# A change to a kernel

A Trainium2 kernel in Tile. Each change is traced through the code before it is run; then its result is given, and at the end why.

## The inputs

From the reference program:

~~~python
D_MODEL = 1024
BATCH = 1
SEQ = 512
DEPTH = 1
SSD_EXPAND = 2
D_INNER = SSD_EXPAND * D_MODEL
SSD_HEAD_DIM = 64
SSD_HEADS = D_INNER // SSD_HEAD_DIM
SSD_GROUPS = 8
SSD_STATE = 128
SSD_CONV = 5
SSD_CHUNK = 128
CONV_DIM = D_INNER + 2 * SSD_GROUPS * SSD_STATE
ATTN_HEAD_DIM = 64
ATTN_Q_HEADS = D_MODEL // ATTN_HEAD_DIM
ATTN_KV_HEADS = 4
ATTN_WIDTH = ATTN_Q_HEADS * ATTN_HEAD_DIM
KV_WIDTH = ATTN_KV_HEADS * ATTN_HEAD_DIM
WINDOW = 128
BLOCK = 128
N_BUCKETS = 32
MAX_DISTANCE = 128
D_FF = 4 * D_MODEL
EPS = 1e-6
IN_SPLITS = (D_INNER, CONV_DIM, 2 * SSD_HEADS, ATTN_WIDTH, KV_WIDTH, KV_WIDTH, 2 * D_MODEL)
N_IN = sum(IN_SPLITS)
kernel_name = 'hybrid_ssd_swa_encoder'
_drawn_inputs = setup_inputs
def setup_inputs(seed: int = 0) -> dict:
    key = jax.random.key(seed)
    ks = jax.random.split(key, 24)
    f32 = jnp.float32
    nrm = lambda k, shape, s: jax.random.normal(k, shape, f32) * s
    gain = lambda k, shape: 1.0 + 0.05 * jax.random.normal(k, shape, f32)
    dt0 = jnp.exp(jax.random.uniform(ks[10], (DEPTH, 2, SSD_HEADS), f32, math.log(1e-3), math.log(1e-1)))
    return {
        'x': jax.random.normal(ks[0], (BATCH, SEQ, D_MODEL), f32),
        'pre_mix_norm': gain(ks[1], (DEPTH, D_MODEL)),
        'w_in': nrm(ks[2], (DEPTH, D_MODEL, N_IN), D_MODEL ** -0.5),
        'b_gate': nrm(ks[3], (DEPTH, 2 * D_MODEL), 0.1),
        'conv_w': nrm(ks[4], (DEPTH, SSD_CONV, 1, CONV_DIM), SSD_CONV ** -0.5),
        'conv_b': nrm(ks[5], (DEPTH, CONV_DIM), 0.02),
        'dt_bias': dt0 + jnp.log(-jnp.expm1(-dt0)),
        'a_log': jnp.log(jax.random.uniform(ks[6], (DEPTH, 2, SSD_HEADS), f32, 1.0, 16.0)),
        'd_skip': gain(ks[7], (DEPTH, SSD_HEADS)),
        'ssd_norm': gain(ks[8], (DEPTH, D_INNER)),
        'w_ssd_out': nrm(ks[9], (DEPTH, D_INNER, D_MODEL), D_INNER ** -0.5),
        'attn_sink': nrm(ks[11], (DEPTH, ATTN_Q_HEADS), 0.5),
        'rel_bias_table': nrm(ks[12], (N_BUCKETS, ATTN_Q_HEADS), 0.5),
        'w_attn_out': nrm(ks[13], (DEPTH, ATTN_WIDTH, D_MODEL), ATTN_WIDTH ** -0.5),
        'w_o': nrm(ks[14], (DEPTH, D_MODEL, D_MODEL), D_MODEL ** -0.5),
        'post_mix_norm': gain(ks[15], (DEPTH, D_MODEL)),
        'pre_mlp_norm': gain(ks[16], (DEPTH, D_MODEL)),
        'w_mlp_in': nrm(ks[17], (DEPTH, D_MODEL, D_FF), D_MODEL ** -0.5),
        'w_mlp_out': nrm(ks[18], (DEPTH, D_FF, D_MODEL), D_FF ** -0.5),
        'post_mlp_norm': gain(ks[19], (DEPTH, D_MODEL)),
    }
def setup_inputs(seed=0):
    import zlib
    import numpy as np
    out = dict(_drawn_inputs(seed))
    spreads = {}
    factors = {'d_skip': 3.011, 'attn_sink': 8.0, 'conv_b': 2.76}
    for name, (base, spread) in spreads.items():
        noise = np.random.default_rng([zlib.crc32(name.encode()), seed]).standard_normal(out[name].shape)
        drawn = base * np.exp(spread * noise) if base else spread * noise
        out[name] = __import__('jax').numpy.asarray(drawn.astype(out[name].dtype))
    for name, factor in factors.items():
        out[name] = (out[name] * factor).astype(out[name].dtype)
    return out
~~~

## The kernel

This version passes the check below. Parts that the changes do not touch are left out, as marked.

~~~python
import math
from collections import deque
from contextlib import ExitStack
import numpy as np
import concourse.bass as bass
import concourse.tile as tile
from concourse import mybir
F32 = mybir.dt.float32
F32R = mybir.dt.float32r
AF = mybir.ActivationFunctionType
ALU = mybir.AluOpType
AX = mybir.AxisListType
PSUM = bass.MemoryType.PSUM
DRAM = bass.MemoryType.DRAM
S, D = 512, 1024
NT = 4
EPS = 1e-6
NEG = -1.0e30
C_Z, C_X, C_B, C_C, C_DT = 0, 2048, 4096, 5120, 6144
C_Q, C_K, C_V, C_GS, C_GA = 6208, 7232, 7488, 7744, 8768
CHUNKS = (1, 0, 2, 3)
ORDER = "xxBCzz"
SLOTS, RAW, SPL, PP, AHEAD, SPARE = 73, 3, 3, 3, 4, 6
LO_MIX = "vp"
LO_DOWN = "p", "p", "p", "vp"
WARM = 6
JOIN = (0, 2, 4, 6)
DEFER, DEFER_BY = (3, 5), 9
WARM2 = 0
EARLY = 30000
NORM2 = 1, 0, 1
LO_V = "pvpvpvpv"
SCAN = dict(load=3, weigh=(-2, -0.5), states=(0, 1), prep=(0, 1.5, 3, 4.5), outs=(2.5, 5.5), rms=9, finish=12,
            x_flip=2, b_flip=2)
LAST = dict(SCAN, prep=(0, 1, 3, 4), outs=(2.5, 5.5), rms=8, finish=10)
HEADS = dict(scores=0, flip=2, values=3.5)
FETCH, STAGE = 2, 1
BUCKET_STARTS = (1, 2, 3, 4, 5, 6, 7, 8, 12, 16, 23, 32, 46, 64, 91)
def host_constants():
    i = np.arange(128)
    cst = np.zeros((128, 512), np.float32)
    cst[:, 0:128] = i[:, None] == i[None, :]
    cst[:, 128:256] = i[:, None] <= i[None, :]
    cst[:, 256:384] = i[:, None] >= i[None, :]
    cst[:, 384:512] = 1.0
    rel = np.arange(512) - 255
# ... lines 47 to 52 left out
class Slots:
    def __init__(self, pool, n, tags):
        self.pool, self.free, self.slot, self.n, self.tags = pool, deque(range(n)), {}, 0, tags
    def get(self, name, shape=(128, 512), dtype=F32):
        s = self.free.popleft()
        self.n += 1
        t = self.pool.tile(list(shape), dtype, tag=f"s{s}", name=f"{name}_{self.n}", bufs=1)
        self.tags[t.tensor.name] = f"s{s}", 1
        self.slot[id(t)] = (s, t)
        return t
    def put(self, *tiles):
        for t in tiles:
            self.free.append(self.slot.pop(id(t))[0])
class Planner:
    HOLD = 4000
    OVERLAP = {"ACT": 95, "DVE": 78, "POOL": 37, "PE": 0, "SP": 0}
    AFTER = {"ACT": 35, "DVE": 34, "POOL": 80, "PE": 53, "SP": 60}
    def __init__(self, instructions, tags, held=()):
# ... lines 71 to 74 left out
        self.depend()
        last = None
        for n, i in enumerate(self.ins):
            if self.eng[n] == "PE":
                last = n
# ... lines 80 to 82 left out
        self.cost = [self.duration(n) for n in range(len(self.ins))]
        self.kind = [self.matmul_kind(n) if e == "PE" else None for n, e in enumerate(self.eng)]
    def matmul_kind(self, n):
        i = self.ins[n]
        outs, ins = self.operands(i.outs), self.operands(i.ins)
        return ins[0].dtype == F32R, i.tile_size[1] == 64 and outs[0].ap[0][1] == 64
    @staticmethod
    def change(a, b):
        t = 0 if a is None or a[1] == b[1] else 190 if b[1] else 147
        return t + (87 if a is not None and b[0] and not a[0] else 0)
    def next_matmul(self, some, ready, t, kind):
        now = sorted(n for n in some if ready[n] <= t)
        first = now[0]
        if kind is None or self.kind[first] == kind:
            return first
        same = [n for n in now if self.kind[n] == kind]
        if not kind[0]:
            other = [n for n in now if not self.kind[n][0]]
            return (same or other or now)[0]
        held = lambda n: ready[n] + (0 if t < EARLY else 2 if self.ins[n].is_transpose else 1) * self.HOLD
        return same[0] if same and min(held(n) for n in now if self.kind[n] != kind) > t else first
    @staticmethod
    def operands(aps):
        return [b for a in aps if (b := getattr(a, "bass_ap", None)) is not None]
    @staticmethod
    def region(ap):
# ... lines 109 to 223 left out
    COLD, LEAD, TAIL = 5600, 1000, 1300
    def transfer(self, n):
        dst, src = self.operands(self.ins[n].outs)[0], self.operands(self.ins[n].ins)[0]
        size = 4 * math.prod(d[1] for d in dst.ap)
        rows = {"rrow": 70, "csT": 120, "csE": 100, "in_w_in": 270, "in_w_mlp_in": 270, "in_w_ssd_out": 270, "in_w_attn_out": 270}
        return size / rows.get(src.tensor.name.rsplit("_", 1)[0].rstrip("01234567") if src.tensor.name.startswith(("cs", "rrow")) else src.tensor.name, 100 if size < 2 ** 17 else 310)
# ... lines 230 to 242 left out
        for _ in self.ins:
# ... lines 244 to 294 left out
class Quantum:
    def __init__(self, chunks, run, release=None):
        self.chunks, self.run = chunks, run
        self.release = len(chunks) if release is None else release
class Trunk:
    def __init__(self, ctx, tc, ins, out, dbg=None):
# ... lines 301 to 304 left out
        pool = lambda name, **kw: ctx.enter_context(tc.tile_pool(name=name, bufs=1, **kw))
# ... lines 306 to 316 left out
    def name(self, s):
        self.n += 1
        return f"{s}_{self.n}"
    def show(self, key, ap):
        if key in self.dbg:
            self.nc.sync.dma_start(self.dbg[key], ap)
    def bank(self, tag, shape=(128, 512)):
        bufs = {"pp": PP, "ps": 8 - PP}[tag]
        t = self.pm.tile([128, 512], F32, tag=tag, name=self.name(tag), bufs=bufs)
        self.tags[t.tensor.name] = tag, bufs
        return t
    def const(self, name, shape, dtype=F32):
        return self.cp.tile(list(shape), dtype, tag=name, name=name)
    def tmp(self, tag, shape, bufs=2, dtype=F32):
        t = self.cp.tile(list(shape), dtype, tag=tag, name=self.name(tag), bufs=bufs)
        self.tags[t.tensor.name] = tag, bufs
        return t
    def bcast_row(self, dst, dram, n, off=0):
        src = bass.AP(tensor=dram.tensor, offset=dram.offset + off, ap=[[0, 128], [1, n]])
        self.nc.sync.dma_start(dst, src)
    def rsqrt_mean(self, out, ssq, n, eps=EPS):
        nc = self.nc
        if ssq.shape[-1] > out.shape[-1]:
            nc.gpsimd.tensor_tensor(out, ssq[:, 0:1], ssq[:, 1:2], op=ALU.add)
            ssq = out
        nc.gpsimd.tensor_scalar(out, ssq, 1.0 / n, eps, op0=ALU.mult, op1=ALU.add)
        w = out.shape[-1]
        nc.gpsimd.tensor_tensor(out, out, self.mhalf[:, 0:1].to_broadcast([128, w]), op=ALU.pow)
    def mm(self, out, lhsT, rhs, start, stop, more=False):
        self.nc.tensor.matmul(out, lhsT, rhs, start=start, stop=stop, skip_group_check=more)
    def tr(self, out, src):
        n = src.shape[0]
        self.nc.tensor.transpose(out, src, self.ident[:n, :n])
    def mm3(self, ps, a, b, first, last, more=False):
        self.mm(ps, a[0], b[0], first, False, more)
        self.mm(ps, a[0], b[1], False, False, more)
        self.mm(ps, a[1], b[0], False, last, more)
    def split(self, hi, lo, src, scale=None):
        nc = self.nc
        if scale is None:
            nc.scalar.copy(hi, src)
            nc.vector.tensor_tensor(lo, src, hi.bitcast(F32), op=ALU.subtract)
        else:
            nc.scalar.activation(hi, src, AF.Copy, scale=scale)
            nc.vector.scalar_tensor_tensor(lo, src, scale, hi.bitcast(F32), op0=ALU.mult, op1=ALU.subtract)
    def split_by(self, hi, lo, src, g):
        self.nc.scalar.activation(hi, src, AF.Copy, scale=g)
        self.nc.vector.scalar_tensor_tensor(lo, src, g, hi.bitcast(F32), op0=ALU.mult, op1=ALU.subtract)
    def at(self, q, fn):
        self.acts.setdefault(max(q, self.now), []).append(fn)
    def later(self, d, fn):
        self.at(self.now + 1 + d, fn)
    def add(self, *quanta):
        self.quanta.extend(quanta)
    def weight_parts(self):
        hi = self.wp.tile([128, 1024], F32R, tag="wh", name=self.name("wh"), bufs=SPL)
        self.tags[hi.tensor.name] = "wh", SPL
        lo = self.wp.tile([128, 1024], F32R, tag="wl", name=self.name("wl"), bufs=SPL)
        self.tags[lo.tensor.name] = "wl", SPL
        return hi, lo
    def chunk_raw(self, i):
        if len(self.chunks[i]) == 2:
            self.chunks[i][0]()
            return
        src, kk, n, _ = self.chunks[i]
        raw = self.wp.tile([128, 1024], F32, tag="wr", name=self.name("wr"), bufs=RAW)
        self.tags[raw.tensor.name] = "wr", RAW
        self.raw[i] = raw[:, :kk * n]
        self.nc.sync.dma_start(raw[:, :kk * n].rearrange("p (k n) -> p k n", k=kk), src)
    def chunk_split(self, i):
# ... lines 387 to 389 left out
        _, kk, n, eng = self.chunks[i]
        raw = self.raw.pop(i)
        m = kk * n
        hi = self.wp.tile([128, 1024], F32R, tag="wh", name=self.name("wh"), bufs=SPL)
# ... lines 394 to 401 left out
        lo = self.wp.tile([128, 1024], F32R, tag="wl", name=self.name("wl"), bufs=SPL)
# ... lines 403 to 425 left out
    def chain(self):
        plan = Planner(self.nc.cur_bb.bb.instructions, self.tags, self.late)
        info = mybir.DependencyInfo(mybir.DependencyClass.NoSync, mybir.DependencyReason.DATA)
        for order in plan.plan().values():
            for a, b in zip(order, order[1:]):
                self.tc.add_manual_dep(plan.ins[b], plan.ins[a].name, info, reason="planned order")
    def emit(self, q):
        while q in self.acts:
            for fn in self.acts.pop(q):
                fn()
# ... lines 436 to 454 left out
        def run(parts):
            ps = self.bank("pp")
            a = act()
            for k in range(nk):
                wh, wl = parts[k // 8]
                self.mm3(ps, (wh[:, k % 8], wl[:, k % 8]), a[k], k == 0, k == nk - 1)
                if k == nk // 2 - 1:
                    self.emit(self.now + 0.5)
            done(ps)
        return Quantum(chunks, run)
    def start(self):
        nc = self.nc
        get, put = self.slots.get, self.slots.put
# ... lines 468 to 481 left out
        for _ in range(WARM):
            self.mm(dummy[:, :128], self.zero, self.zero, True, True)
        self.x0, self.wv = {}, []
        def load_x(t):
            self.x0[t] = [get("x") for _ in range(2)]
            for j in range(2):
                nc.sync.dma_start(self.x0[t][j], self.d_x[0, t * 128:(t + 1) * 128, j * 512:(j + 1) * 512])
        def load_v(k0, k1):
            w = self.wp.tile([128, 1024], F32, tag="wr", name=self.name("wr"), bufs=RAW)
            self.tags[w.tensor.name] = "wr", RAW
            w = w[:, :(k1 - k0) * 320].rearrange("p (k n) -> p k n", n=320)
            for a, b, c in ((0, 256, C_V), (256, 320, C_DT)):
                nc.sync.dma_start(w[:, :, a:b], self.d_w_in[k0 * 128:k1 * 128, c:c + b - a].rearrange("(k p) n -> p k n", p=128))
            for k in range(k0, k1):
                hi, lo = (get("wv", (128, 320), F32R) for _ in range(2))
                nc.scalar.copy(hi, w[:, k - k0])
                (nc.vector if LO_V[k] == "v" else nc.gpsimd).tensor_tensor(lo, w[:, k - k0], hi.bitcast(F32), op=ALU.subtract)
                self.wv.append((hi, lo))
# ... lines 500 to 508 left out
        for _ in range(WARM2):
# ... lines 510 to 520 left out
    def norm_x(self, t):
        nc = self.nc
        get, put = self.slots.get, self.slots.put
# ... lines 524 to 531 left out
        for j in range(2):
            nc.vector.scalar_tensor_tensor(junk[j], x[j], r, self.gb[j], op0=ALU.mult, op1=ALU.mult)
            ps = self.bank("ps")
            for k in range(4):
                self.tr(ps[:, k * 128:(k + 1) * 128], junk[j][:, k * 128:(k + 1) * 128])
# ... lines 537 to 541 left out
    def later_constants(self):
        cst = self.const("cst", [128, 384])
        self.U, self.L, self.ones = (cst[:, i * 128:(i + 1) * 128] for i in range(3))
        self.UL = cst[:, :256].rearrange("p (d s) -> p d s", d=2)
        self.nc.sync.dma_start(cst, self.d_cst[:, 128:])
    def transpose_split(self, src, name, tag="ps"):
        ps = self.bank(tag)
        for t in range(NT):
            self.tr(ps[:, t * 128:(t + 1) * 128], src(t))
        hi, lo = self.slots.get(name, dtype=F32R), self.slots.get(name, dtype=F32R)
        self.split(hi, lo, ps)
        return hi, lo
    def scan_constants(self):
        nc = self.nc
        dsk = self.slots.get("dsk", (128, 32))
        self.bcast_row(dsk, self.d_d_skip, 32)
        self.dcol = self.const("dcol", [128, 16])
        for i in range(2):
            a = slice(i * 64, (i + 1) * 64)
            nc.vector.tensor_copy(self.dcol[a], dsk[a].rearrange("p (b u) -> p b u", u=2)[:, :, i])
        self.slots.put(dsk)
        self.ones_r = self.const("ones_r", [128, 128], F32R)
        nc.scalar.copy(self.ones_r, self.ones)
    def norm_rows(self, name):
        g = [self.slots.get(name) for _ in range(2)]
        for j in range(2):
            self.bcast_row(g[j], self.__dict__["d_" + name], 512, j * 512)
        return g
    def vectors(self):
        nc = self.nc
        get, put = self.slots.get, self.slots.put
# ... lines 573 to 580 left out
        self.cv = self.const("cv", [128, 232])
        ps = self.bank("ps")
        self.tr(ps[:, 0:112], v1[:112, :])
        self.tr(ps[:, 112:232], v2[:120, :])
        nc.scalar.activation(self.cv[:, :224], ps[:, :224], AF.Copy, scale=0.5)
        nc.scalar.copy(self.cv[:, 224:], ps[:, 224:232])
        put(v1, v2)
        self.wtap = lambda t, b: self.cv[:, t * 32 + b:t * 32 + b + 1]
# ... lines 589 to 592 left out
    def bias_rows(self):
        nc = self.nc
        get, put = self.slots.get, self.slots.put
        tab, hot = get("tab", (128, 16)), get("hot")
        nc.vector.memset(tab[32:33], NEG)
        nc.sync.dma_start(tab[:32], self.d_rel_bias_table)
        nc.sync.dma_start(hot[:33], self.d_hot)
        ps = self.bank("ps")
        self.mm(ps[:16, :], tab[:33], hot[:33], True, True)
        rows = get("rows")
        nc.vector.tensor_copy(rows[:16], ps[:16, :])
        self.brow = self.dp.tile([16, 512], F32, name="brow")
# ... lines 605 to 608 left out
    def v_quantum(self, some, after):
        nc = self.nc
        def run(_):
            ps = [self.bank("ps" if t else "pp") for t in some]
            for lowest in (False, True):
                for t, p in zip(some, ps):
                    tok = slice(t * 128, (t + 1) * 128)
                    for a, b in ((0, 1),) if lowest else ((0, 0), (1, 0)):
                        if (t, a, b) == ((some[0], 1, 0) if len(some) == 1 else NORM2):
                            for u in after:
                                self.norm_x(u)
                        for k in range(8):
                            self.mm(p[:, :320], self.h[k][a][:, tok], self.wv[k][b], a + b + k == 0, b == 1 and k == 7)
            for t, p in zip(some, ps):
                if t % 2 == 0:
                    self.V.append(self.slots.get("V", (128, 2, 256)))
                nc.scalar.copy(self.V[t // 2][:, t % 2], p[:, :256])
                nc.vector.tensor_tensor(self.dtv[:, t], p[:, 256:320], self.dt_bias[:, 0], op=ALU.add)
            if t == 3:
                for a in self.wv:
                    self.slots.put(*a)
                self.dt_math()
        return Quantum([], run)
    def dt_math(self):
        nc = self.nc
        get, put = self.slots.get, self.slots.put
        bias = self.dt_bias
        self.tables = [get("tables", (128, 2, 4, 64)) for _ in range(3)]
        self.ncs = self.tables[2][:, 0]
        self.dt, self.cs, self.dec, self.coef = (self.tables[i // 2][:, i % 2] for i in range(4))
        v = self.dtv
        e, r, s2, p, al = [get("dtw", (128, 4, 64)) for _ in range(5)]
        w = v, e, r, s2, p, al
        nc.scalar.activation(e, v, AF.Abs)
        nc.scalar.activation(e, e, AF.Exp, scale=-1.0)
        nc.vector.tensor_scalar(r, e, 2.0, None, op0=ALU.add)
        nc.vector.reciprocal(r, r)
        nc.vector.tensor_tensor(e, e, r, op=ALU.mult)
        nc.vector.tensor_tensor(s2, e, e, op=ALU.mult)
        nc.vector.tensor_scalar(p, s2, 1.0 / 19, None, op0=ALU.mult)
        for n in (17, 15, 13, 11, 9, 7, 5, 3):
            nc.vector.scalar_tensor_tensor(p, p, 1.0 / n, s2, op0=ALU.add, op1=ALU.mult)
        nc.vector.scalar_tensor_tensor(p, p, 1.0, e, op0=ALU.add, op1=ALU.mult)
        nc.vector.tensor_scalar(v, v, 0.0, None, op0=ALU.max)
        nc.vector.scalar_tensor_tensor(self.dt, p, 2.0, v, op0=ALU.mult, op1=ALU.add)
        nc.scalar.activation(bias[:, 1], bias[:, 1], AF.Exp)
        nc.vector.scalar_tensor_tensor(al, self.dt, -1.0, bias[:, 1].unsqueeze(1).to_broadcast([128, 4, 64]),
                                       op0=ALU.mult, op1=ALU.mult)
        def sums():
            pc = self.bank("ps")
            pc3 = pc[:, :256].rearrange("p (c h) -> p c h", c=4)
            self.mm(pc3[:, :, 0:32], self.U, al[:, :, 0:32], True, True)
            self.mm(pc3[:, :, 32:64], self.L, al[:, :, 32:64], True, True)
            pt = self.bank("ps")
            self.mm(pt[:, :256], self.ones, al, True, True)
            nc.vector.tensor_copy(self.cs, pc3)
            nc.vector.tensor_scalar(self.ncs, self.cs, -1.0, None, op0=ALU.mult)
            pt3 = pt[:, :256].rearrange("p (c h) -> p c h", c=4)
            nc.scalar.activation(self.dec, pt3, AF.Exp)
            nc.vector.tensor_tensor(self.coef, pt3, self.cs, op=ALU.subtract)
            nc.scalar.activation(self.coef, self.coef, AF.Exp)
            nc.vector.tensor_tensor(self.coef, self.coef, self.dt, op=ALU.mult)
            put(*w)
        def rows():
            px = self.bank("ps")
            for a in range(2):
                self.tr(px[:, a * 128:(a + 1) * 128], self.cs[:, 2 * a:2 * a + 2].rearrange("p c h -> p (c h)"))
            csr, cse = get("csr", (128, 256)), get("cse", (128, 256))
            nc.vector.tensor_copy(csr, px[:, :256])
            nc.scalar.activation(cse, px[:, :256], AF.Exp)
            self.csT = self.dp.tile([64, 512], F32, name="csT")
            self.csE = self.dp.tile([64, 512], F32, name="csE")
            for dst, src in ((self.csT, csr), (self.csE, cse)):
                for c in range(2):
                    nc.sync.dma_start(dst.rearrange("h (a c t) -> c h a t", a=2, c=2)[c],
                                      src[c * 64:(c + 1) * 64].rearrange("h (a t) -> h a t", a=2))
            put(csr, cse)
            self.show("dt", self.dt)
            self.show("cs", self.cs)
        self.later(5, sums)
        self.later(6, rows)
    def kv_quanta(self):
        nc = self.nc
        get = self.slots.get
        self.KH, self.KL, self.V = [], [], []
        def k_done(ps):
            for j in range(2):
                a = slice(j * 64, j * 64 + 64)
                b = slice(64 - j * 64, 128 - j * 64)
                KH, KL = get("KH", dtype=F32R), get("KL", dtype=F32R)
                nc.scalar.copy(KH[a], ps[a])
                nc.vector.tensor_tensor(KL[a], ps[a], KH[a].bitcast(F32), op=ALU.subtract)
                nc.scalar.copy(KH[b], ps[a])
                nc.scalar.copy(KL[b], KL[a].bitcast(F32))
                self.KH.append(KH)
                self.KL.append(KL)
        hh = lambda: self.h
        return [self.cm(self.d_w_in, C_K + 128 * i, hh, k_done) for i in range(2)]
    def backward(self, ap):
        return ap.rearrange("p (n t) -> p n t", t=128)[:, :, ::-1]
    def q_quantum(self, i):
        nc = self.nc
        blocks = lambda ap: ap.rearrange("p (n t) -> p n t", t=128)
        def done(ps):
            for u in range(2):
                a = slice(u * 64, u * 64 + 64)
                b = slice(64 - u * 64, 128 - u * 64)
                q = self.slots.get("Q", dtype=F32R)
                self.Q[2 * i + u] = q
                back = self.backward(ps[a])
                nc.scalar.activation(blocks(q[a]), back, AF.Copy, scale=0.125)
                nc.vector.scalar_tensor_tensor(blocks(q[b]), back, 0.125, blocks(q[a]).bitcast(F32), op0=ALU.mult, op1=ALU.subtract)
        return self.cm(self.d_w_in, C_Q + 128 * i, lambda: self.h, done)
    def attn_bias(self, h):
        bt = self.bt[h] = self.slots.get("bt", (128, 384))
        base = self.brow[h:h + 1]
        self.nc.sync.dma_start(bt, bass.AP(tensor=base.tensor, offset=base.offset, ap=[[1, 128], [1, 384]]))
    def attn_scores(self, h):
# ... lines 727 to 730 left out
        P = []
        for n in range(4):
            j0, j1 = (128 if n == 0 else 0), (256 if n == 3 else 384)
            k0, w = n * 128 - 128 + j0, j1 - j0
            ps = self.bank("ps")
            tok = slice(n * 128, (n + 1) * 128)
            self.mm(ps[:, :w], q[:, tok], self.KH[j][:, k0:k0 + w], True, False)
            self.mm(ps[:, :w], q[:, tok], self.KL[j][:, k0:k0 + w], False, True)
            p = self.slots.get("P", (128, 384))
            nc.vector.tensor_tensor_reduce(p[:, :w], ps[:, :w], bt[:, j0:j1], 1.0, self.sink[:, h:h + 1],
                                           ALU.add, ALU.max, mx[:, n:n + 1])
            P.append((p, w))
        self.slots.put(q, bt)
        if h % 4 == 3:
            self.slots.put(self.KH[j], self.KL[j])
        nc.vector.tensor_scalar(mx, mx, -1.0, None, op0=ALU.mult)
        for n in range(4):
            p, w = P[n]
            nc.scalar.activation(p[:, :w], p[:, :w], AF.Exp, bias=mx[:, n:n + 1], accum_out=sm[:, n:n + 1])
        nc.scalar.activation(es, mx, AF.Exp, bias=self.sink[:, h:h + 1])
        nc.vector.tensor_tensor(sm, sm, es, op=ALU.add)
        nc.vector.reciprocal(sm, sm)
        for n in range(4):
            p, w = P[n]
            nc.vector.tensor_scalar(p[:, :w], p[:, :w], sm[:, n:n + 1], None, op0=ALU.mult)
        self.P[h] = P
    def attn_flip(self, h):
        self.T[h] = []
        for n, (p, w) in enumerate(self.P.pop(h)):
            pt = self.bank("ps")
            for b in range(w // 128):
                self.tr(pt[:, b * 128:(b + 1) * 128], p[:, b * 128:(b + 1) * 128])
            self.slots.put(p)
            pT = self.slots.get("pT", (128, 384))
            (self.nc.vector.tensor_copy if n % 2 else self.nc.scalar.copy)(pT[:, :w], pt[:, :w])
            self.T[h].append((pT, w))
    def attn_values(self, k):
        T = [self.T.pop(2 * k + u) for u in range(2)]
        j = k // 2
        po = self.bank("ps")
        for n in range(4):
            nb = T[0][n][1] // 128
            for b in range(nb):
                blk = max(n - 1, 0) + b
                v = self.V[blk // 2][:, blk % 2, j * 64:(j + 1) * 64]
                for u in range(2):
                    self.mm(po[u * 64:(u + 1) * 64, n * 128:(n + 1) * 128], v, T[u][n][0][:, b * 128:(b + 1) * 128],
                            b == 0, b == nb - 1)
        for pT, _ in T[0] + T[1]:
            self.slots.put(pT)
# ... lines 781 to 786 left out
    def gate_quantum(self, m, dst):
        def done(ps):
            t = dst[m] = self.slots.get("gate")
            self.nc.scalar.activation(t, ps, AF.Tanh, bias=self.gbias(m), scale=0.5)
            if m >= 8:
                self.spill(m)
        return self.cm(self.d_w_in, C_GS + m * 128, lambda: self.h, done)
    def spill(self, m):
        t = self.gate.pop(m)
        self.nc.sync.dma_start(self.gd[(m - 8) * 128:(m - 7) * 128], t)
        self.slots.put(t)
    def fetch(self, m):
        t = self.gate[m] = self.slots.get("gate")
        self.nc.sync.dma_start(t, self.gd[(m - 8) * 128:(m - 7) * 128])
    def attn_out_quantum(self, m):
        def done(ps):
            t = self.gate[8 + m]
            self.nc.vector.scalar_tensor_tensor(t, t, 1.0, ps, op0=ALU.add, op1=ALU.mult)
            self.spill(8 + m)
            if m == 7:
                for hi, lo in self.at_:
                    self.slots.put(hi, lo)
        return self.cm(self.d_w_attn_out[0], m * 128, lambda: self.at_, done)
    def conv(self, u, ps, b):
        nc = self.nc
        nc.scalar.activation(u, ps, AF.Identity, scale=self.wtap(2, b), bias=self.cbias(b))
        for t in (0, 1, 3, 4):
            d = t - 2
            a, e = max(0, -d), S - max(0, d)
            nc.vector.scalar_tensor_tensor(u[:, a:e], ps[:, a + d:e + d], self.wtap(t, b), u[:, a:e],
                                           op0=ALU.mult, op1=ALU.add)
    def silu2(self, out, half, scale=1.0):
        th = self.slots.get("th")
        self.nc.scalar.activation(th, half, AF.Tanh, scale=scale)
        self.nc.vector.scalar_tensor_tensor(out, th, 1.0, half, op0=ALU.add, op1=ALU.mult)
        self.slots.put(th)
    def ssd_quanta(self, g):
        nc = self.nc
        get, put = self.slots.get, self.slots.put
# ... lines 826 to 842 left out
        def x_done(i):
            def done(ps):
                u = get("u")
                self.conv(u, ps, 2 * g + i)
                self.silu2(u, u)
                st["u"].append(u)
                if i == 1:
                    self.later(SCAN["x_flip"], x_flip)
            return done
        def b_flip():
            pt = self.bank("ps")
            for t in range(4):
                self.tr(pt[:, t * 128:(t + 1) * 128], st["B"][:, t * 128:(t + 1) * 128])
            st["bt"] = get("bt", dtype=F32R), get("bt", dtype=F32R)
            self.split(*st["bt"], pt)
        def bc_done(key, blk):
            def done(ps):
                u = get(key)
                self.conv(u, ps, blk)
                self.silu2(u, u)
                st[key] = u
                if key == "B":
                    self.later(SCAN["b_flip"], b_flip)
            return done
        def z_done(i):
            def done(ps):
                if i == 0:
                    st["z"] = [get("z", (128, 2, 2, 128)) for _ in range(2)]
                th = get("th")
                nc.scalar.activation(th, ps, AF.Tanh, scale=0.5)
                for j in range(2):
                    half = lambda ap: ap[:, j * 256:(j + 1) * 256].rearrange("p (c t) -> p c t", c=2)
                    nc.vector.scalar_tensor_tensor(st["z"][j][:, :, i], half(th), 1.0, half(ps), op0=ALU.add, op1=ALU.mult)
                put(th)
            return done
# ... lines 878 to 885 left out
    def ssd_steps(self, g):
        nc = self.nc
        get, put = self.slots.get, self.slots.put
        st = self.grp[g]
        hd = slice(4 * g, 4 * g + 4)
        v4 = lambda ap: ap.rearrange("p (h c) -> p h c", h=4)
        dirs = {0: (0,), 1: (0, 1), 2: (0, 1), 3: (1,)}
        cols = lambda ds: slice(ds[0] * 256, ds[-1] * 256 + 256)
        by_dir = lambda t, c: t[:, c, :].rearrange("p (d h) -> p d h", d=2)[:, :, hd]
        xs = lambda c: st["x"][c // 2][:, (c % 2) * 256:(c % 2 + 1) * 256]
        ch, ps = [{} for _ in range(4)], {}
        def weigh(cs):
            st.setdefault("xd", {})
            for c in cs:
                xd = get("xd")
                for d in dirs[c]:
                    nc.gpsimd.tensor_tensor(v4(xd[:, d * 256:(d + 1) * 256]), v4(xs(c)),
                                            by_dir(self.coef, c)[:, d].unsqueeze(2).to_broadcast([128, 4, 64]), op=ALU.mult)
                hi, lo = st["xd"][c] = get("xh", dtype=F32R), get("xl", dtype=F32R)
                sl = cols(dirs[c])
                nc.scalar.copy(hi[:, sl], xd[:, sl])
                nc.vector.tensor_tensor(lo[:, sl], xd[:, sl], hi[:, sl].bitcast(F32), op=ALU.subtract)
                put(xd)
        def state(c):
            xd, p = st["xd"].pop(c), self.bank("ps")
            sl, tok = cols(dirs[c]), slice(c * 128, (c + 1) * 128)
            self.mm3(p[:, sl], [b[:, tok] for b in st["bt"]], [x[:, sl] for x in xd], True, True)
            put(*xd)
            return p
        def states0():
            st["pv"] = [get("pv") for _ in range(3)]
            p = state(0)
            nc.scalar.copy(st["pv"][0][:, 0:256], p[:, 0:256])
            p = state(3)
            nc.scalar.copy(st["pv"][1][:, 256:512], p[:, 256:512])
        def states1():
            a, b, e = st["pv"]
            lo, hi = slice(0, 256), slice(256, 512)
            def carry(d, src, src_chunk, dst, part):
                sl = (lo, hi)[d]
                dec = by_dir(self.dec, src_chunk)[:, d].unsqueeze(2).to_broadcast([128, 4, 64])
                nc.gpsimd.tensor_tensor(v4(dst[:, sl]), v4(src[:, sl]), dec, op=ALU.mult)
                nc.vector.tensor_tensor(dst[:, sl], part[:, sl], dst[:, sl], op=ALU.add)
            p1, p2 = state(1), state(2)
            carry(0, a, 1, b, p1)
            carry(1, b, 2, a, p2)
            carry(0, b, 2, e, p2)
            carry(1, a, 1, e, p1)
            st["enter"] = [e, a, b, e]
        def load(c):
            def run():
                ch[c]["r"] = get("rf"), get("rb")
                for d, r in enumerate(ch[c]["r"]):
                    base = self.csT[32 * d + 4 * g:32 * d + 4 * g + 4, c * 128:(c + 1) * 128]
                    nc.sync.dma_start(v4(r), bass.AP(tensor=base.tensor, offset=base.offset, ap=[[0, 128], [512, 4], [1, 128]]))
                ch[c]["E"] = get("E", (128, 2, 2, 128))
                for d in dirs[3 - c]:
                    base = self.csE[32 * d + 4 * g:32 * d + 4 * g + 4, c * 128:(c + 1) * 128]
                    for i in range(2):
                        src = bass.AP(tensor=base.tensor, offset=base.offset + i * 512, ap=[[0, 64], [1024, 2], [1, 128]])
                        nc.sync.dma_start(ch[c]["E"][i * 64:(i + 1) * 64, d], src)
            return run
        def similar(j):
            pc, both = self.bank("ps"), get("cb", (128, 2, 2, 128))
            st["cb"] = both
            for u in range(2):
                tok = slice((2 * j + u) * 128, (2 * j + u + 1) * 128)
                self.mm(pc[:, u * 128:(u + 1) * 128], st["B"][:, tok], st["C"][:, tok], True, True)
            products = pc[:, :256].rearrange("p (u t) -> p u t", u=2).unsqueeze(2)
            nc.vector.tensor_tensor(both, products.to_broadcast([128, 2, 2, 128]),
                                    self.UL.unsqueeze(1).to_broadcast([128, 2, 2, 128]), op=ALU.mult)
        def prep(c):
            def run():
                rf, rb = ch[c]["r"]
                cb = st["cb"][:, c % 2]
                cs, ncs, dt = by_dir(self.cs, c), by_dir(self.ncs, c), by_dir(self.dt, c)
                m, n = get("m"), get("n")
                nc.gpsimd.tensor_tensor(v4(rb), v4(rb), cs[:, 1].unsqueeze(2).to_broadcast([128, 4, 128]), op=ALU.subtract)
                for h in range(4):
                    nc.scalar.activation(v4(rf)[:, h], v4(rf)[:, h], AF.Identity, bias=ncs[:, 0, h:h + 1])
                nc.vector.tensor_tensor(rf, rf, rb, op=ALU.min)
                nc.scalar.activation(rf, rf, AF.Exp)
                for h in range(4):
                    nc.scalar.activation(v4(n)[:, h], cb[:, 0], AF.Copy, scale=dt[:, 0, h:h + 1])
                    nc.scalar.activation(v4(m)[:, h], cb[:, 1], AF.Copy, scale=dt[:, 1, h:h + 1])
                nc.vector.tensor_tensor(m, m, n, op=ALU.add)
                nc.vector.tensor_tensor(m, m, rf, op=ALU.mult)
                put(rf, rb, n)
                if c in (0, 3):
                    put(st["cb"])
                ch[c]["m"] = m
            return run
        def cross(j):
            def run():
                cs = (1, 0) if j == 0 else (2, 3)
                yos = {}
                for c in cs:
                    yo = yos[c] = self.bank("ps").rearrange("p (d i t) -> p d i t", d=2, i=2)
                    for d in dirs[3 - c]:
                        for i in range(2):
                            S = st["enter"][c][:, d * 256 + i * 128:d * 256 + (i + 1) * 128]
                            self.mm(yo[:, d, i], S, st["C"][:, c * 128:(c + 1) * 128], True, True)
                for c in cs:
                    dd = slice(dirs[3 - c][0], dirs[3 - c][-1] + 1)
                    E = ch[c]["E"]
                    nc.vector.tensor_tensor(E[:, dd], yos[c][:, dd], E[:, dd], op=ALU.mult)
            return run
        def within(j):
            def run():
                cs = (1, 0) if j == 0 else (2, 3)
                w = st["w"][j]
                yd = self.bank("ps").rearrange("p (c i t) -> p c i t", c=2, i=2)
                for c in cs:
                    x, m = xs(c), ch[c]["m"]
                    for i in range(2):
                        for u in range(2):
                            h = 2 * i + u
                            self.mm(yd[u * 64:(u + 1) * 64, c % 2, i], x[:, h * 64:(h + 1) * 64], v4(m)[:, h], True, True)
                    put(m)
                nc.vector.tensor_tensor(w, yd, w, op=ALU.add)
            return run
        def total(j):
            def run():
                cs = (1, 0) if j == 0 else (2, 3)
                w = st["w"][j]
                for c in cs:
                    wc, E = w[:, c % 2], ch[c]["E"]
                    for d in dirs[3 - c]:
                        nc.gpsimd.tensor_tensor(wc, wc, E[:, d], op=ALU.add)
                    put(E)
            return run
        def gated(j):
            def run():
                cs = (1, 0) if j == 0 else (2, 3)
                w = st["w"][j]
                for c in cs:
                    wc = w[:, c % 2]
                    nc.gpsimd.tensor_tensor(wc, wc, st["z"][j][:, c % 2], op=ALU.mult)
                if "ssq" not in st:
                    st["ssq"] = get("ssq")
                sq = get("sq", (128, 2, 2, 128))
                nc.scalar.activation(sq, w, AF.Square)
                half = st["ssq"][:, j * 256:(j + 1) * 256].rearrange("p (c t) -> p c t", c=2)
                nc.gpsimd.tensor_tensor(half, sq[:, :, 0], sq[:, :, 1], op=ALU.add)
                put(sq)
                if j == 1:
                    put(*st["x"], *st["z"])
                    hi, lo = st["sq"] = get("sh", dtype=F32R), get("sl", dtype=F32R)
                    self.split(hi, lo, st["ssq"])
                    put(st["ssq"])
            return run
        def outs(j):
            def run():
                cross(j)()
                total(j)()
                if j == 1:
                    put(st["B"], st["C"], *st["bt"], *st["pv"])
                    if g not in DEFER:
                        inner()
            return run
        def inner():
            within(0)()
            within(1)()
            gated(0)()
            gated(1)()
        def rms():
            ps = self.bank("ps")
            for n, part in enumerate(st["sq"]):
                self.mm(ps, self.ones_r, part, n == 0, n == 1)
            r = st["rstd"] = get("rstd")
            nc.scalar.copy(r[:1], ps[:1])
            col = self.tmp("rcol", [128, 4], 2)
            row = self.dp.tile([2, 512], F32, name=f"rrow{g}")
# ... lines 1059 to 1079 left out
    def place_head(self, h, q):
        at = lambda d: round(2 * (q + d)) / 2
        self.at(at(-2), lambda: self.attn_bias(h))
        self.at(at(HEADS["scores"]), lambda: self.attn_scores(h))
        self.at(at(HEADS["flip"]), lambda: self.attn_flip(h))
        if h % 2:
            k = h // 2
            self.joined.append(k)
            if k not in JOIN:
                some, self.joined = self.joined, []
                self.at(at(HEADS["values"]), lambda: [self.attn_values(i) for i in some])
# ... lines 1091 to 1113 left out
    def split_y(self, k0, k1):
        nc = self.nc
        if k0 == 0:
            self.wy = self.wide()[1]
            self.slots.put(*self.tables)
        for k in range(k0, k1):
            hi, lo = self.wy[k - 6] if 6 <= k < 14 else self.twin("y")
            nc.scalar.copy(hi, self.yT[k])
            nc.vector.tensor_tensor(lo, self.yT[k], hi.bitcast(F32), op=ALU.subtract)
            self.slots.put(self.yT[k])
            self.ys.append((hi, lo))
    def ssd_out_done(self, ps, m):
        nc = self.nc
        t = self.gate[m]
        nc.vector.scalar_tensor_tensor(t, t, 1.0, ps, op0=ALU.add, op1=ALU.mult)
        nc.vector.tensor_tensor(t, t, self.gate[8 + m], op=ALU.add)
        self.slots.put(self.gate.pop(8 + m))
        self.mix_first(m, t)
        if m >= 4:
            self.mix_second(m - 4)
        if m == 7:
            for a in self.ys[:6] + self.ys[14:]:
                self.slots.put(*a)
    def wide(self):
        t = []
        for i in range(4):
            a = self.sp.tile([128, 4, 512], F32R, tag=f"b{i}", name=self.name("b"), bufs=1)
            self.tags[a.tensor.name] = f"b{i}", 1
            t.append(a)
        return t, [(t[k // 4][:, k % 4], t[2 + k // 4][:, k % 4]) for k in range(8)]
    def twin(self, name):
        return self.slots.get(name + "h", dtype=F32R), self.slots.get(name + "l", dtype=F32R)
    @staticmethod
    def halves(p):
        return tuple(x[:, :256] for x in p), tuple(x[:, 256:] for x in p)
    def mix_first(self, m, g):
        k, i = m % 4, m // 4
        if i == 0:
            p = self.twin("fa")
            self.mheld.append({"A12": p})
            self.mf[k]["A11"], self.mf[k]["A12"] = self.halves(p)
        self.split(*self.mf[k][("A11", "A12")[i]], g[:, :256])
# ... lines 1156 to 1175 left out
        def part(k0, k1, c, n):
            return w[k0 * 128:k1 * 128, c:c + n].rearrange("(k p) n -> p k n", p=128), k1 - k0, n, "p"
        def most(parts):
            ps = self.bank("pp")
            banks.append(ps)
            for k in range(14):
                wh, wl = parts[k // 8]
                self.mm3(ps, (wh[:, k % 8], wl[:, k % 8]), self.ys[k], k == 0, False)
        def rest(parts):
            wh, wl = parts[0]
            for m, ps in enumerate(banks):
                c = slice(m * 128, (m + 1) * 128)
                for k in (14, 15):
                    self.mm3(ps, (wh[:, k - 14, c], wl[:, k - 14, c]), self.ys[k], False, k == 15)
                self.ssd_out_done(ps, m)
# ... lines 1191 to 1193 left out
    def reload_x1(self):
        for t in range(NT):
            for j in range(2):
                x1 = self.x1[t][j] = self.slots.get("x1")
                self.nc.sync.dma_start(x1, self.x1d[t * 128:(t + 1) * 128, j * 512:(j + 1) * 512])
    def load_x(self):
        self.x1d = self.dp.tile([512, 1024], F32, name="x1d")
        self.x1 = [[self.slots.get("x1") for _ in range(2)] for _ in range(NT)]
        for t in range(NT):
            for j in range(2):
                self.nc.sync.dma_start(self.x1[t][j], self.d_x[0, t * 128:(t + 1) * 128, j * 512:(j + 1) * 512])
        self.g2 = self.norm_rows("post_mix_norm")
        self.x2 = {}
        for t in range(NT):
            self.x2[t] = [self.slots.get("x2") for _ in range(2)]
            for a, b in zip(self.x2[t], self.x1[t]):
                self.nc.scalar.activation(a, b, AF.Copy, scale=self.rst0[:, t:t + 1])
    def held_back(self, fn):
        n = len(self.nc.cur_bb.bb.instructions)
        fn()
        self.late |= {i.name for i in self.nc.cur_bb.bb.instructions[n:]}
# ... lines 1215 to 1235 left out
        def src(i, j, k):
            r0 = (4 * i + k) * 128
            return self.d_w_o[0, r0:r0 + 128, j * 512:(j + 1) * 512]
        def done(t, j, ps, _):
            if (t, j) not in acc:
                acc[t, j] = self.slots.get("h2")
                self.nc.scalar.copy(acc[t, j], ps)
            else:
                left[t, j] -= 1
                self.nc.vector.tensor_tensor(acc[t, j], acc[t, j], ps, op=ALU.add)
            if all((t, i) in acc and left[t, i] == 0 for i in range(2)):
                self.mix_done(t, [acc[t, i] for i in range(2)])
# ... lines 1248 to 1312 left out
        get, put = self.slots.get, self.slots.put
# ... lines 1314 to 1337 left out
    def block(i):
        part, n = divmod(i, 8)
        return 8 * part + n // 2 + 4 * (n % 2)
    def up_quantum(self, i):
        return self.cm(self.d_w_mlp_in[0], self.block(i) * 128, lambda: self.h2, lambda ps: self.up_done(ps, i))
    def up_halves(self, n):
# ... lines 1344 to 1347 left out
        def product(m, t2):
            wh, wl = held[m]
            tok = slice(t2 * 256, (t2 + 1) * 256)
            for k in range(8):
                hi, lo = self.h2[k]
                self.mm3(banks[m][:, tok], (wh[:, k], wl[:, k]), (hi[:, tok], lo[:, tok]), k == 0, k == 7)
        def first(parts):
            held.extend(parts)
            for m in range(n):
                banks.append(self.bank("pp" if m < 2 else "ps"))
                product(m, 0)
        def second(m):
            def run(_):
                product(m, 1)
                self.up_done(banks[m], m)
            return run
        return [Quantum(chunks, first, 0)] + [Quantum([], second(m), 1) for m in range(n)]
    def fold(self, steps, src, ops, held, done, lo, tags, staged=None):
        nc = self.nc
        get, put = self.slots.get, self.slots.put
# ... lines 1368 to 1377 left out
        add = lambda c, a, b: nc.vector.tensor_tensor(c, a, b, op=ALU.add)
# ... lines 1379 to 1391 left out
        def chunk(n, c):
            ks = 2 * c, 2 * c + 1
            def loads():
                for x in need[n]:
                    for k in ks:
                        raw[x, k] = get("wd")
                        nc.sync.dma_start(raw[x, k], staged[x][k * 128:(k + 1) * 128] if x[0] == "T" else
                                          src(int(x[1]) - 1, int(x[2]) - 1, k))
# ... lines 1400 to 1414 left out
            return loads, make
        def product(a, b, bank, after, last):
            def run(parts):
                first = bank not in banks
                if first:
                    banks[bank] = [self.bank(tags[bank]) for _ in range(2)]
                for u in range(2):
                    tok = slice(u * 128, (u + 1) * 128)
                    for c in [slice(0, 512)] if not last or u == 0 else [slice(0, 256), slice(256, 512)]:
                        for k in range(4):
                            hi, low = ops[k][a]
                            wh, wl = parts[k // 2][0][k % 2]
                            self.mm3(banks[bank][u][:, c], (hi[:, tok], low[:, tok]), (wh[:, c], wl[:, c]),
                                     first and k == 0, k == 3, not first)
                        for t, j in after:
                            done(2 * t + u, j, banks[bank][u], c)
                for f in held + [{a: part[1]} for part in parts]:
                    put(*f.pop(a, ()))
# ... lines 1433 to 1438 left out
        def src(i, j, k):
            r0 = (8 * part + 4 * i + k) * 128
            return self.d_w_mlp_out[0, r0:r0 + 128, j * 512:(j + 1) * 512]
        left = {(t, j): 1 if t > 1 and j == 0 else 2 for t in range(4) for j in range(2)}
        def done(t, j, ps, c):
            if (t, j) not in self.acc:
                self.acc[t, j] = self.slots.get("acc")
                self.nc.scalar.copy(self.acc[t, j], ps)
            else:
                self.nc.vector.tensor_tensor(self.acc[t, j][:, c], self.acc[t, j][:, c], ps[:, c], op=ALU.add)
            left[t, j] -= c.stop == 512
            if part == 3 and (left[t, j] == 0 or left[t, j] == 1 and c.stop == 256):
                self.down_done(t, j, c)
# ... lines 1452 to 1485 left out
    def build(self):
# ... lines 1487 to 1493 left out
        self.gd = self.dp.tile([1024, 512], F32, name="gd")
# ... lines 1495 to 1522 left out
        self.wot = {f"T{i}": self.dp.tile([512, 512], F32, name=f"wot{i}") for i in range(1, 5)}
# ... lines 1524 to 1544 left out
        self.run_quanta()
def hybrid_encoder_kernel(ctx, tc, ins, out, dbg=None):
    Trunk(ctx, tc, ins, out, dbg).build()
_INS = ["x", "pre_mix_norm", "w_in", "b_gate", "conv_w", "conv_b", "dt_bias", "a_log", "d_skip", "ssd_norm",
        "w_ssd_out", "attn_sink", "rel_bias_table", "w_attn_out", "w_o", "post_mix_norm", "pre_mlp_norm",
        "w_mlp_in", "w_mlp_out", "post_mlp_norm"]
def kernel(**inputs):
# ... lines 1552 to 1557 left out
    for name, a in list(given.items()) + [("cst", cst), ("hot", hot)]:
        arrays[f"in_{name}"] = a
        args[name] = nc.dram_tensor(f"in_{name}", a.shape, mybir.dt.from_np(a.dtype), kind="ExternalInput").ap()
    out = nc.dram_tensor("out_0", (1, S, D), F32, kind="ExternalOutput").ap()
# ... lines 1562 to 1566 left out
~~~

## The check

Each version is built for the chip and then run in the instruction-level simulator with its race detector on. The run must end, and the outputs must be finite and agree with the reference within bounds. A version can fail by a data race, a semaphore race, a deadlock, NaN or inf, wrong values, a read of memory that it has not written, or a refusal by the build. The simulator fills memory that was never written with NaN and refuses most reads of bytes that still belong to an earlier tile. Tile gives a tile its slot at its first write; tiles of one tag take their slots in the order in which the code first writes them, while other ready work may be reordered; a deadlock over slots is found when the kernel is built.

## Change 1, to the kernel above

~~~diff
--- before.py
+++ after.py
@@ -633,9 +633,11 @@
         nc = self.nc
         get, put = self.slots.get, self.slots.put
         bias = self.dt_bias
-        self.tables = [get("tables", (128, 2, 4, 64)) for _ in range(3)]
-        self.ncs = self.tables[2][:, 0]
-        self.dt, self.cs, self.dec, self.coef = (self.tables[i // 2][:, i % 2] for i in range(4))
+        self.tables = [get("tables", (128, 2, 4, 64)) for _ in range(2)]
+        self.dec, self.coef, self.nb, far = (self.tables[i // 2][:, i % 2] for i in range(4))
+        self.far = far.rearrange("p c h -> p (c h)").rearrange("p (d t) -> p d t", d=2)
+        dtc = get("dtc", (128, 2, 4, 64))
+        self.dt, self.cs = (dtc[:, i] for i in range(2))
         v = self.dtv
         e, r, s2, p, al = [get("dtw", (128, 4, 64)) for _ in range(5)]
         w = v, e, r, s2, p, al
@@ -662,7 +664,9 @@
             pt = self.bank("ps")
             self.mm(pt[:, :256], self.ones, al, True, True)
             nc.vector.tensor_copy(self.cs, pc3)
-            nc.vector.tensor_scalar(self.ncs, self.cs, -1.0, None, op0=ALU.mult)
+            nc.vector.tensor_scalar(e, self.dt, 1e-36, None, op0=ALU.max)
+            nc.scalar.activation(e, e, AF.Ln)
+            nc.vector.tensor_tensor(self.nb, e, self.cs, op=ALU.subtract)
             pt3 = pt[:, :256].rearrange("p (c h) -> p c h", c=4)
             nc.scalar.activation(self.dec, pt3, AF.Exp)
             nc.vector.tensor_tensor(self.coef, pt3, self.cs, op=ALU.subtract)
@@ -682,9 +686,8 @@
                 for c in range(2):
                     nc.sync.dma_start(dst.rearrange("h (a c t) -> c h a t", a=2, c=2)[c],
                                       src[c * 64:(c + 1) * 64].rearrange("h (a t) -> h a t", a=2))
-            put(csr, cse)
-            self.show("dt", self.dt)
-            self.show("cs", self.cs)
+            put(csr, cse, dtc)
+            nc.vector.tensor_scalar(self.far, self.UL, -1.0, -NEG, op0=ALU.add, op1=ALU.mult)
         self.later(5, sums)
         self.later(6, rows)
     def kv_quanta(self):
@@ -946,34 +949,28 @@
                         nc.sync.dma_start(ch[c]["E"][i * 64:(i + 1) * 64, d], src)
             return run
         def similar(j):
-            pc, both = self.bank("ps"), get("cb", (128, 2, 2, 128))
+            pc, both = self.bank("ps"), get("cb", (128, 2, 128))
             st["cb"] = both
             for u in range(2):
                 tok = slice((2 * j + u) * 128, (2 * j + u + 1) * 128)
                 self.mm(pc[:, u * 128:(u + 1) * 128], st["B"][:, tok], st["C"][:, tok], True, True)
-            products = pc[:, :256].rearrange("p (u t) -> p u t", u=2).unsqueeze(2)
-            nc.vector.tensor_tensor(both, products.to_broadcast([128, 2, 2, 128]),
-                                    self.UL.unsqueeze(1).to_broadcast([128, 2, 2, 128]), op=ALU.mult)
+            nc.scalar.copy(both.rearrange("p u t -> p (u t)"), pc[:, :256])
         def prep(c):
             def run():
                 rf, rb = ch[c]["r"]
                 cb = st["cb"][:, c % 2]
-                cs, ncs, dt = by_dir(self.cs, c), by_dir(self.ncs, c), by_dir(self.dt, c)
-                m, n = get("m"), get("n")
-                nc.gpsimd.tensor_tensor(v4(rb), v4(rb), cs[:, 1].unsqueeze(2).to_broadcast([128, 4, 128]), op=ALU.subtract)
-                for h in range(4):
-                    nc.scalar.activation(v4(rf)[:, h], v4(rf)[:, h], AF.Identity, bias=ncs[:, 0, h:h + 1])
-                nc.vector.tensor_tensor(rf, rf, rb, op=ALU.min)
-                nc.scalar.activation(rf, rf, AF.Exp)
-                for h in range(4):
-                    nc.scalar.activation(v4(n)[:, h], cb[:, 0], AF.Copy, scale=dt[:, 0, h:h + 1])
-                    nc.scalar.activation(v4(m)[:, h], cb[:, 1], AF.Copy, scale=dt[:, 1, h:h + 1])
-                nc.vector.tensor_tensor(m, m, n, op=ALU.add)
-                nc.vector.tensor_tensor(m, m, rf, op=ALU.mult)
-                put(rf, rb, n)
+                nb = by_dir(self.nb, c)
+                for d, e in ((0, nc.vector), (1, nc.gpsimd)):
+                    r = (rf, rb)[d]
+                    e.tensor_tensor(v4(r), v4(r), self.far[:, d].unsqueeze(1).to_broadcast([128, 4, 128]), op=ALU.add)
+                    for h in range(4):
+                        nc.scalar.activation(v4(r)[:, h], v4(r)[:, h], AF.Exp, bias=nb[:, d, h:h + 1])
+                nc.vector.tensor_tensor(rf, rf, rb, op=ALU.add)
+                nc.vector.tensor_tensor(v4(rf), v4(rf), cb.unsqueeze(1).to_broadcast([128, 4, 128]), op=ALU.mult)
+                put(rb)
                 if c in (0, 3):
                     put(st["cb"])
-                ch[c]["m"] = m
+                ch[c]["m"] = rf
             return run
         def cross(j):
             def run():
~~~

### Trace

1. The diff, hunk by hunk.
   - `dt_math` head: `tables` goes from three tiles to two. `dec, coef, nb, far` take their four halves, and `far` is viewed as [128, 2, 128]. A new slot tile `dtc` holds `dt` and `cs`. `ncs` goes.
   - `sums`: the write of `ncs` goes. `e` is rewritten as max(dt, 1e-36), then Ln, then `nb = e - cs`.
   - `rows`: `dtc` is returned with `csr, cse`. The two `show` calls go. `far` is written from `self.UL`.
   - `similar`: `cb` shrinks to [128, 2, 128]. A ScalarE copy from the `ps` bank replaces the masked VectorE product.
   - `prep`: slots `m` and `n` go. Both `rf` and `rb` get a mask added and an Exp with bias `nb`, are summed, and are multiplied by `cb`. `rf` becomes `ch[c]["m"]`.

2. Shapes of the tables. `tables[i // 2][:, i % 2]` for i = 0..3 gives tile 0 halves 0 and 1, then tile 1 halves 0 and 1. Each is [128, 4, 64], or 256 contiguous floats. `far` becomes [128, 256], then [128, 2, 128], and `self.UL` is `cst[:, :256]` viewed as [128, 2, 128]. The shapes agree. `nb` and `far` are disjoint halves of one tile.

3. Is the mask right? `(UL + (-1.0)) * (-NEG)` with NEG = -1e30 gives (1-1)·1e30 = 0 where the mask is 1, and (0-1)·1e30 = -1e30 where it is 0. Plane d=0 is `i[:, None] <= i[None, :]`, partition s ≤ column t, which is the forward direction. Plane d=1 is s ≥ t. On the diagonal both are open, as both U and L kept it in the removed product. The value is finite in fp32.

4. Is the algebra equal? The removed form is cb·(U·dt_f + L·dt_b)·exp(min(f, b)), with f = cs_f[t]-cs_f[s] and b = cs_b[t]-cs_b[s]. `al` is negative, so `cs` from `U` falls with t. For s < t, f ≤ 0 and b ≥ 0, so min picks f. The new form is cb·(exp(f + ln dt_f) on s ≤ t, plus exp(b + ln dt_b) on s ≥ t). For s=3, t=10 only the forward term lives: dt_f·exp(f). For s=10, t=3 it is dt_b·exp(b). For s=t it is dt_f + dt_b. All three match.

5. Overflow: can Exp meet a large positive argument? For s > t in the forward plane, cs[t]-cs[s] could be in the hundreds, but the mask is added first: `e.tensor_tensor(v4(r), v4(r), self.far...)` comes before the activation. -1e30 absorbs both r and the bias, and exp gives 0. Open entries are at most dt. No inf arises, and no 0·inf either.

6. Ln of zero or of a negative value? `nc.vector.tensor_scalar(e, self.dt, 1e-36, None, op0=ALU.max)` bounds it below at a normal fp32 number, with logarithm near -83. A clamped dt would contribute about 1e-36, so no visible change. ScalarE offers Ln, and its set with exp exists in the Trainium skill's page "ScalarE: Activation LUTs"; loads are placed by the compiler.

7. Rounding. The old code took cs[t]-cs[s] in one step; the new one rounds `ln dt - cs[s]` first. With A up to 16 and a mean dt near 0.16, |cs| reaches about 330, where half an ulp is 1.5e-5. That is a relative error of some 1e-5 in the strongest-decay heads, smaller elsewhere. `cs` itself already carries sums of that size in fp32. The bound of the check is not printed; this stays a small residual.

8. Lifetime of `e` in `sums`. `e` belongs to `w`, and `put(*w)` is the last line of `sums`, after the read in `nb`. `p` and `self.dt` used the old `e` before; Tile orders the overwrite after those reads. Three steps on `e` cross VectorE → ScalarE → VectorE, each through the same tile, so each gets its semaphore from the tracked dependency.

9. Lifetime of `dtc`. Readers of `dt`: `al`, the max line, and the `coef` product in `sums`. Readers of `cs`: `nb`, `coef`, and the two transposes in `rows`. `sums` is at `later(5)`, `rows` at `later(6)`, and the return comes after the transposes are issued. `prep` no longer names `self.dt` or `self.cs`; `weigh` uses `coef` and `states1` uses `dec`. The printed code has no other reader. Lines 878-885 and 1059-1079 are left out and are not guessed at. A successor in that slot waits for the accessors of `dtc`, whatever the planner's order, since its release depends on them.

10. Who writes `far` and `nb` before the first `prep`? `prep` reads `ch[c]["r"]`, made by `load`, and `load` reads `self.csT`, an attribute created in `rows`. So `load`, hence `prep`, is traced after `rows` has begun, and `rows` is one function that ends with the `far` write. `nb` is written in `sums`, earlier. `self.UL` comes from the same `cst` as `self.U`, which `sums` needs already.

11. `similar` and its indices. `both.rearrange("p u t -> p (u t)")` is [128, 256], against `pc[:, :256]`. Both 128-column matmuls write all of it with start flags. ScalarE may read PSUM and writes SBUF here. A `rearrange` straight on a tile also occurs in `self.bank("ps").rearrange(...)`. In `prep`, c%2 picks u: c=1 takes u=1 of j=0, c=2 takes u=0 of j=1. Partitions are s (from B), columns t (from C), matching `rf`. The PSUM reader moved from VectorE to ScalarE; the bank's next matmul is ordered behind it.

12. Operands in `prep`. `self.far[:, d].unsqueeze(1)` is [128, 1, 128], broadcast to [128, 4, 128]. GpSimd takes `rb` and `far`, both SBUF. `nb[:, d, h:h + 1]` is [128, 1] fp32, legal as a bias. The loops write h = 0..3, all four 128-column blocks, so the sum reads 512 written columns. Both `r` tiles are filled for every c, since `load` enumerates both without `dirs`.

13. Slots. Through `rows`, 2 tables plus `dtc` equal the earlier three; afterwards one fewer is held. In `prep`, two `get` calls vanish and only `rb` returns early; `rf` stays until `put(m)` in `within`, one slot per chunk as `m` had. For g in 3 and 5 (`DEFER`) the held count per chunk is the same. `cb` is returned at c = 0 and 3 as before. `split_y` returns the two tables by `*self.tables`, so nothing is returned twice. `popleft` never meets an emptier list than before. The planner's bodies are partly left out and carry no verdict.

14. Weighing. No fault was followed to its end. The riskiest new access is the early return of `dtc`; it is closed by `prep` reading only `self.nb` and `self.far`, and by `load` needing `self.csT` from `rows`. Next come the extra rounding in `nb` and any omitted reader of `cs` or `dt`. The forecast is that the version passes.

Verdict before the run: it passes the check (chance of passing: 88 in 100).

### Result

The version passed the check. It also gave the right result on a Trainium2 chip.

## Why change 1 passed

A near version produced NaN or inf:

~~~text
NonfiniteError: dt.float32@rf_107_1079_set+256:[[512, 128], [1, 128]]_acted has 854 nonfinite elements, 5.21240234375%
~~~

From that version to this one (the hunks that bear on the fault; one other is left out):

~~~diff
--- before.py
+++ after.py
@@ -636,5 +635,6 @@
         bias = self.dt_bias
         self.tables = [get("tables", (128, 2, 4, 64)) for _ in range(2)]
-        self.dec, self.coef, self.nb = (self.tables[i // 2][:, i % 2] for i in range(3))
+        self.dec, self.coef, self.nb, far = (self.tables[i // 2][:, i % 2] for i in range(4))
+        self.far = far.rearrange("p c h -> p (c h)").rearrange("p (d t) -> p d t", d=2)
         dtc = get("dtc", (128, 2, 4, 64))
         self.dt, self.cs = (dtc[:, i] for i in range(2))
@@ -688,4 +688,5 @@
                                       src[c * 64:(c + 1) * 64].rearrange("h (a t) -> h a t", a=2))
             put(csr, cse, dtc)
+            nc.vector.tensor_scalar(self.far, self.UL, -1.0, -NEG, op0=ALU.add, op1=ALU.mult)
         self.later(5, sums)
         self.later(6, rows)
@@ -949,12 +950,10 @@
             return run
         def similar(j):
-            pc, both = self.bank("ps"), get("cb", (128, 2, 2, 128))
+            pc, both = self.bank("ps"), get("cb", (128, 2, 128))
             st["cb"] = both
             for u in range(2):
                 tok = slice((2 * j + u) * 128, (2 * j + u + 1) * 128)
                 self.mm(pc[:, u * 128:(u + 1) * 128], st["B"][:, tok], st["C"][:, tok], True, True)
-            products = pc[:, :256].rearrange("p (u t) -> p u t", u=2).unsqueeze(2)
-            nc.vector.tensor_tensor(both, products.to_broadcast([128, 2, 2, 128]),
-                                    self.UL.unsqueeze(1).to_broadcast([128, 2, 2, 128]), op=ALU.mult)
+            nc.scalar.copy(both.rearrange("p u t -> p (u t)"), pc[:, :256])
         def prep(c):
             def run():
@@ -962,15 +961,15 @@
                 cb = st["cb"][:, c % 2]
                 nb = by_dir(self.nb, c)
-                for d, r in enumerate((rf, rb)):
+                for d, e in ((0, nc.vector), (1, nc.gpsimd)):
+                    r = (rf, rb)[d]
+                    e.tensor_tensor(v4(r), v4(r), self.far[:, d].unsqueeze(1).to_broadcast([128, 4, 128]), op=ALU.add)
                     for h in range(4):
                         nc.scalar.activation(v4(r)[:, h], v4(r)[:, h], AF.Exp, bias=nb[:, d, h:h + 1])
-                    nc.vector.scalar_tensor_tensor(v4(r), v4(r), BIG, cb[:, d].unsqueeze(1).to_broadcast([128, 4, 128]),
-                                                   op0=ALU.min, op1=ALU.mult)
-                m = rf
-                nc.vector.tensor_tensor(m, rf, rb, op=ALU.add)
+                nc.vector.tensor_tensor(rf, rf, rb, op=ALU.add)
+                nc.vector.tensor_tensor(v4(rf), v4(rf), cb.unsqueeze(1).to_broadcast([128, 4, 128]), op=ALU.mult)
                 put(rb)
                 if c in (0, 3):
                     put(st["cb"])
-                ch[c]["m"] = m
+                ch[c]["m"] = rf
             return run
         def cross(j):
~~~

The place most likely to break is the Exp in `prep`. Of the 128 by 128 entries per head and direction, those on the closed side of the diagonal have a positive decay difference: in the forward plane, for s > t, cs[t] - cs[s] is the sum of dt·A between the two positions. Once this plus ln dt, which `nb` adds, passes about 88.7, fp32 exp is inf. The old kernel avoided that with `op=ALU.min` over both directions before Exp. The change removes the min. What replaces it is `self.far[:, d]` added before Exp: 0 on the open side, -1e30 on the closed side, so Exp gives 0 there.

The near version exponentiated the unmasked `r`. It applied `BIG` through `op0=ALU.min`, and the mask inside `cb`, only after Exp. The message names the activation's result in `rf`, offset 256, so block h = 2 of the forward tile. Its 854 nonfinite elements are 5.2124% of 16384 = 128·128, one such block. The simulator stopped at the Exp output, so whether the later clamp would have given right values is not run.

The deciding rule, no nonfinite result of an activation, comes from the message. The exponent's sign comes from the code. The passing version also gave the right result on the chip.

The trace in hindsight. The forecast was right. Step 5 decided it: it asks whether Exp can meet a large positive argument and closes that with the `far` addition before the activation; step 4 supplies the signs.

Step 8 has one false phrase: "`p` and `self.dt` used the old `e` before". `r`, `s2` and `p` read `e`; `self.dt` is formed from `p` and `v` and does not read it. The ordering conclusion stands.

The figures hold on recount: 16·0.16·128 is about 328, half an ulp there is 1.5e-5, and ln(1e-36) is about -82.9. The pass settles step 7's doubt about rounding for this check, and step 9's about an omitted reader of `dt` or `cs`. Steps 9 and 13 touched left-out lines and said so.

To carry over. When a min that bounds an exponent is replaced by separate exponentials per direction, check that the closed side is masked before Exp; a clamp or mask after it does not stop the simulator from refusing the inf.
